# Two transformer layers: neighbourhood attention, gated delta recurrence and mixture of experts

A Trainium2 kernel in raw Bass, and a series of changes to it. Each change is traced through the code, then its result is given.

Each engine runs its own hand-written program inside one `nc.Block`, and semaphores alone order them. The tensor engine numbers its jobs in `job`, raising `for_dve` or `for_act` on the last matmul of each. The vector engine rotates through banks 0 to 3 and the scalar engine through banks 4 to 6. The sync engine streams weight slabs into ring slots, while the pool engine loads attention biases, gathers token rows for each expert and gathers expert results by `idx_row`. Experts run in pairs inside `Fori` loops with room for `CAP` tokens each, and rounds under `If(top > CAP)` handle any overflow.

## The inputs

The reference program's inputs, by name, type and shape:

~~~text
x_prompt: float32 [1, 128, 1024]
x_sample: float32 [1, 256, 1024]
c: float32 [1, 1024]
cache_k: float32 [1, 2, 128, 8, 64]
cache_v: float32 [1, 2, 128, 8, 64]
state_ssm: float32 [1, 2, 2, 4, 128, 128]
c_ctx: float32 [1024]
ada_w: float32 [2, 1024, 6144]
ada_b: float32 [2, 6144]
norm1_g: float32 [2, 1024]
norm2_g: float32 [2, 1024]
w_in: float32 [2, 1024, 3600]
w_out: float32 [2, 1024, 1024]
na_qn_g: float32 [2, 64]
na_kn_g: float32 [2, 64]
na_rpb: float32 [2, 8, 15, 31]
gdn_conv_w: float32 [2, 5, 1536]
gdn_a_log: float32 [2, 2, 4]
gdn_dt_bias: float32 [2, 2, 4]
gdn_norm_g: float32 [2, 128]
moe_w_rg: float32 [2, 1024, 4]
moe_b_rg: float32 [2, 4]
moe_w_re: float32 [2, 1024, 16]
moe_b_re: float32 [2, 16]
moe_w1: float32 [2, 16, 1024, 512]
moe_w3: float32 [2, 16, 1024, 512]
moe_w2: float32 [2, 16, 512, 1024]
~~~

## The kernel

This version passes the check below. Parts that the changes do not touch are left out, as marked.

~~~python
from contextlib import ExitStack
import concourse.bass as bass
import numpy as np
from concourse import mybir
ALU = mybir.AluOpType
ACT = mybir.ActivationFunctionType
F32 = mybir.dt.float32
BF16 = mybir.dt.bfloat16
I32 = mybir.dt.int32
U32 = mybir.dt.uint32
AX = mybir.AxisListType.X
P = 128
D = 1024
KC = D // P
CTX, LAT, PAST = 128, 256, 128
TOK = CTX + LAT
TILES = TOK // P
STREAM = [0, 1, 1]
DEPTH = 2
HEADS, HD = 8, 64
GRID_W, ROWS, NA_KW = 64, LAT // 64, 16
RPB_H, RPB_W = 15, 31
GH, GD = 4, 128
CONV = 5
N_IN = 3600
BA = 4 * GH
EXPERTS, GROUPS, PER = 16, 4, 4
FF = 512
EPS = 1e-6
BIG = 1.0e30
SLAB = 4096
N_ADA, N_WIN, N_OUT, N_MOE = 12, 7, 2, 3 * EXPERTS
PRE = N_ADA + N_WIN + N_OUT
PER_LAYER = PRE + N_MOE
PRE_SLOTS = 5
MOE_SLOTS = [1, 2, 3, 5, 4, 0]
CHUNKS = [(0, 0), (1, 2), (2, 1)]
OUTS = [[0], [], [1, 2]]
N_SMALL = 3 * DEPTH + 7
LEVELS = 7
# ... lines 41 to 85 left out
class Counts:
    def __init__(self):
        self.seen = {}
    def __call__(self, sem, more=1):
        self.seen[sem.name] = self.seen.get(sem.name, 0) + more
        return self.seen[sem.name]
def over(ap, n):
    return ap.unsqueeze(2).broadcast_to([ap.shape[0], ap.shape[1], n])
def heads(ap, n):
    return ap.unsqueeze(1).broadcast_to([ap.shape[0], n, ap.shape[1]])
def flat(a):
    return a.rearrange("p h n -> p (h n)")
def program(nc, x_prompt, x_sample, c, cache_k, cache_v, state_ssm, c_ctx, ada_w, ada_b, norm1_g,
# ... lines 99 to 101 left out
    OVER = (TOK + CAP - 1) // CAP - 1
    ctx = ExitStack()
    with ctx:
        def sb(name, shape, dt=F32):
            return ctx.enter_context(nc.sbuf_tensor(name, shape, dt))
        def sem(name):
            return ctx.enter_context(nc.semaphore(name))
        bank = [ctx.enter_context(nc.psum_tensor(f"bank{i}", [P, 512], F32)) for i in range(8)]
        tok_dram = nc.dram_tensor("tok_dram", [TOK, D], F32, kind="Internal").ap()
        expert_dram = nc.dram_tensor("expert_dram", [(1 + OVER) * EXPERTS * CAP, D], F32, kind="Internal").ap()
# ... lines 112 to 141 left out
        at_now = [0]
        def take(n, reset=None):
            if reset is not None:
                at_now[0] = reset
            at_now[0] += n
            assert at_now[0] <= 19456, at_now[0]
            return arena[:, at_now[0] - n:at_now[0]]
# ... lines 149 to 151 left out
        zg = take(3 * 512).rearrange("p (t n) -> p t n", t=TILES)
        z = take(3 * 512, 6144).rearrange("p (t n) -> p t n", t=TILES)
        v_sb = take(3 * 512).rearrange("p (t n) -> p t n", t=TILES)
        v_past = take(512)
        k_past = take(512)
        qT = take(4 * TOK).rearrange("p (h n) -> p h n", h=4)
        kT = take(4 * 512).rearrange("p (h n) -> p h n", h=4)
        bias = take(2 * 1024).rearrange("p (b h n) -> p b h n", b=2, h=4)
        z_k = take(3 * 512, at_now[0] - 2048).rearrange("p (t n) -> p t n", t=TILES)
        at_now[0] += 512
        scratch = at_now[0]
        sq = take(1024).rearrange("p (b n) -> p b n", b=2)
        take(768)
        p_sb = take(768).rearrange("p (b n) -> p b n", b=2)
        pT = take(768).rearrange("p (b n) -> p b n", b=2)
        o_na = z[:, 0, :]
        SQ0 = scratch
        xn = take(2048, scratch).rearrange("p (b n) -> p b n", b=2)
        CW = 2 + CTX + 2 + 2 + LAT + 2
        CO = CW - 4
        conv_in = take(2 * CW, scratch + 1024).rearrange("p (b n) -> p b n", b=2)
        conv_acc = take(2 * CO).rearrange("p (b n) -> p b n", b=2)
        conv_e = take(CO)
        take(0, 6144)
        gb = [[take(512).rearrange("p (h n) -> p h n", h=GH) for _ in range(11)] for _ in range(2)]
# ... lines 177 to 192 left out
        def sm(n):
            at_small[0] += n
            assert at_small[0] <= 1024
            return small[:, at_small[0] - n:at_small[0]]
        def smt(n):
            return sm(TILES * n).rearrange("p (t n) -> p t n", t=TILES)
# ... lines 199 to 228 left out
        kv_stored = sem("kv_stored")
        conv_in_ready = sem("conv_in_ready")
        conv_ready = sem("conv_ready")
        conv_exp = sem("conv_exp")
        silu_ready = sem("silu_ready")
        zg_in = sem("zg_in")
        gates_x = sem("gates_x")
        gates_e = sem("gates_e")
        gq_normed = sem("gq_normed")
        bias_in = sem("bias_in")
        bias_ready = sem("bias_ready")
        s_ready = sem("s_ready")
        pT_ready = sem("pT_ready")
        pv_done = sem("pv_done")
        o_na_ready = sem("o_na_ready")
        decay_rhs = sem("decay_rhs")
        gsum_ready = sem("gsum_ready")
        gexp_ready = sem("gexp_ready")
        gdn_scaled = sem("gdn_scaled")
        lvl_ready = sem("lvl_ready")
        state_in = sem("state_in")
        state_out = sem("state_out")
        og_ready = sem("og_ready")
        x_ready = sem("x_ready")
        diag_ready = sem("diag_ready")
# ... lines 254 to 271 left out
        def slot(s):
            return ring[:, s, :] if s < PRE_SLOTS else slot5
        def wide(s):
            return slot(s).rearrange("p (k n) -> p k n", k=KC)
        def pre_slot(i):
            return i % PRE_SLOTS
        def pre_arrived(eng, l, i):
            s = pre_slot(i)
            per = len(range(s, PRE, PRE_SLOTS))
            eng.wait_ge(slab_in[s], 16 * (l * per + i // PRE_SLOTS + 1))
        def store_debug(eng, name, ap):
            if debug and name in debug:
                eng.dma_start(debug[name], ap).then_inc(out_stored, 16)
        slab_job = {}
        job = {}
        block = ctx.enter_context(nc.Block())
        @block.tensor
        def _(pe):
            n = Counts()
            jobs = {"dve": 0, "act": 0}
            def dve_bank(*name):
                b = jobs["dve"]
                jobs["dve"] += 1
                job[name] = b + 1
                if b >= 4:
                    pe.wait_ge(dve_emptied, b - 3)
                return bank[b % 4]
# ... lines 299 to 305 left out
            def mm(out, lhsT, rhs, start=True, stop=True):
                return nc.tensor.matmul(out, lhsT, rhs, start=start, stop=stop)
            def tr(out, src, rows_=P):
                return nc.tensor.transpose(out, src, ident[0:rows_, 0:rows_])
            def tr4(b, src):
                for q in range(4):
                    last = tr(b[:, q * P:(q + 1) * P], src[:, q * P:(q + 1) * P])
                return last
# ... lines 314 to 320 left out
            for l in range(DEPTH):
                def mod_cols(i):
                    pe.wait_ge(dve_emptied, job["mod_row", l, i])
                    b = dve_bank("mod_col", l, i)
                    for q in range(4):
                        last = tr(b[:, 2 * q:2 * q + 2], mrow[:, i % 2, q * P:(q + 1) * P], 2)
                    last.then_inc(for_dve, 1)
# ... lines 328 to 346 left out
                def token_major(i, t):
                    w = wide(pre_slot(i))
                    b = act_bank("win", l, i, t)
                    for k in range(KC):
                        last = mm(b[:], hT[:, k, t * P:(t + 1) * P], w[:, k, :], k == 0, k == KC - 1)
                    last.then_inc(for_act, 1)
                    slab_job[l, i] = ("act", jobs["act"])
                for i in range(N_ADA, N_ADA + 3):
                    pre_arrived(pe, l, i)
                    for t in range(TILES):
                        token_major(i, t)
                        if i > N_ADA:
                            pe.wait_ge(zn_ready, n(zn_ready))
                            b = act_bank("qkT", l, i - N_ADA - 1, t)
                            tr4(b, (z, z_k)[i - N_ADA - 1][:, t, :]).then_inc(for_act, 1)
                pe.wait_ge(past_in, 32 * (l + 1))
                b = act_bank("past", l)
                tr4(b, k_past).then_inc(for_act, 1)
                def conv_cols(f):
                    pe.wait_ge(silu_ready, n(silu_ready))
                    b = act_bank("conv_back", l, f)
                    off = (0, CTX + 4, CTX + 4 + P)
                    for t in range(TILES):
                        last = tr(b[:, t * P:(t + 1) * P], conv_acc[:, f % 2, off[t]:off[t] + P])
                    last.then_inc(for_act, 1)
                for f in range(12):
                    i = N_ADA + 3 + f // 4
# ... lines 374 to 377 left out
                    for k in range(KC):
                        last = mm(b[:, 0:TOK], w[:, k, (f % 4) * P:(f % 4 + 1) * P], hT[:, k, :], k == 0, k == KC - 1)
                    last.then_inc(for_act, 1)
                    slab_job[l, i] = ("act", jobs["act"])
                    if f:
# ... lines 383 to 395 left out
                units = [(t, h) for t in range(TILES) for h in range(HEADS)]
                def score(u):
                    t, h = units[u]
                    half = slice(64 * (h % 2), 64 * (h % 2) + 64)
# ... lines 400 to 424 left out
                def mixed_cols(ready, src, *name):
                    pe.wait_ge(ready, n(ready))
                    tr4(act_bank(*name), src).then_inc(for_act, 1)
# ... lines 428 to 441 left out
                for step in range(3):
# ... lines 443 to 492 left out
                    for d in range(2):
                        pe.wait_ge(dve_emptied, job["tu", l, step, LEVELS - 1, d])
                        b = act_bank("wT", l, step, d)
                        for h in range(GH):
                            last = mm(b[:, h * P:(h + 1) * P], gb[d][3][:, h, :], gb[d][4][:, h, :])
                        last.then_inc(for_act, 1)
                    for d in range(2):
                        pe.wait_ge(act_emptied, job["wT", l, step, d])
# ... lines 501 to 526 left out
                def gate_rows(which):
                    for s in range(2):
                        for half in range(2):
                            pe.wait_ge(diag_ready, n(diag_ready))
                            b = dve_bank("gate", l, which, s, half)
                            mm(b[:], ones, silu_a[:, half, :]).then_inc(for_dve, 1)
# ... lines 533 to 550 left out
                for t in range(TILES):
                    for half in range(2):
                        b = act_bank("tok", l, t, half)
                        for q in range(4):
                            last = tr(b[:, q * P:(q + 1) * P], hT[:, 4 * half + q, t * P:(t + 1) * P])
                        last.then_inc(for_act, 1)
                pe.wait_ge(routed, l + 1)
                b = dve_bank("place", l)
# ... lines 559 to 565 left out
                def run_experts(s, slab_sems, first):
                    def tokens(e, j, pair):
                        pe.wait_ge(s["gathered"][j], 16 * (pair + 1))
                        for half in range(2):
                            tr4(bank[half], x_e[:, j, half * 512:(half + 1) * 512]).then_inc(s["transposed"], 1)
                    def up(e, j, pair):
                        w1, w3 = (wide(MOE_SLOTS[3 * j + m]) for m in range(2))
                        pe.wait_ge(s["xT"], e * 2 + 2)
                        pe.wait_ge(slab_sems[3 * j], 16 * (pair + 1))
                        for k in range(KC):
                            last = mm(bank[2 + j][:], xT_e[:, j, k, :], w1[:, k, :], k == 0, k == KC - 1)
                        last.then_inc(s["a_full"], 1)
                        pe.wait_ge(slab_sems[3 * j + 1], 16 * (pair + 1))
                        for k in range(KC):
                            last = mm(bank[4 + j][:], xT_e[:, j, k, :], w3[:, k, :], k == 0, k == KC - 1)
                        last.then_inc(s["b_full"], 1)
                    def down(e, j, pair, first_ever=False):
                        w2 = slot(MOE_SLOTS[3 * j + 2]).rearrange("p (k n) -> p k n", k=4)
                        pe.wait_ge(s["h"], e + 1)
                        tr4(bank[0], h_e[:, j, :]).then_inc(s["hTp"], 1)
                        pe.wait_ge(s["hT"], e + 1)
                        pe.wait_ge(slab_sems[3 * j + 2], 16 * (pair + 1))
                        for half in range(2):
                            if not first_ever:
                                pe.wait_ge(s["y"], e * 2 + half - 1)
                            for k in range(4):
                                last = mm(bank[6 + half][:], hT_e[:, j, k, :], w2[:, k, half * 512:(half + 1) * 512],
                                          k == 0, k == 3)
                            last.then_inc(s["y_full"], 1)
                    for group in range(4):
                        g = first // 4 + group
                        pe.wait_ge(s["sel"], g + 1)
                        if g >= 2:
                            pe.wait_ge(s["list_taken"], g - 1)
                        for e in range(4):
                            for t in range(TILES):
                                last = mm(bank[6 + group % 2][:, 2 * e:2 * e + 2], sel[:, t, e, :], tokid_b[:, t, :],
                                          t == 0, t == TILES - 1)
                        last.then_inc(s["list_full"], 1)
                    pe.wait_ge(s["list_taken"], first // 4 + 4)
                    pair = first // 2
                    tokens(first, 0, pair)
                    up(first, 0, pair)
                    tokens(first + 1, 1, pair)
                    up(first + 1, 1, pair)
                    down(first, 0, pair, first == 0)
                    with pe.Fori(1, EXPERTS // 2) as i:
                        e = i * 2 + first
                        tokens(e, 0, i + pair)
                        up(e, 0, i + pair)
                        down(e - 1, 1, i + (pair - 1))
                        tokens(e + 1, 1, i + pair)
                        up(e + 1, 1, i + pair)
                        down(e, 0, i + pair)
                    down(first + EXPERTS - 1, 1, pair + EXPERTS // 2 - 1)
                    pe.wait_ge(s["y"], 2 * (first + EXPERTS))
# ... lines 622 to 631 left out
        def _(sp):
# ... lines 633 to 640 left out
            def expert_slabs(i, l):
                for j in range(2):
                    e = l * EXPERTS + 2 * i + j
                    yield moe_w1.rearrange("l e (k p) n -> p (l e) k n", p=P)[:, bass.ds(e, 1)]
                    yield moe_w3.rearrange("l e (k p) n -> p (l e) k n", p=P)[:, bass.ds(e, 1)]
                    yield moe_w2.rearrange("l e (k p) n -> p (l e) k n", p=P)[:, bass.ds(e, 1)]
            def put(s, src, done):
                dst = slot(s).rearrange("p (o k n) -> p o k n", o=1, k=src.shape[2])
                sp.dma_start(dst, src).then_inc(done, 16)
            def slab_done(l, i):
                who, no = slab_job[l, i]
                sp.wait_ge(for_dve if who == "dve" else for_act, no)
            def moe_done(s, m, e):
                e = e + m // 3
                if m % 3 == 2:
                    sp.wait_ge(s["y_full"], e * 2 + 2)
                else:
                    sp.wait_ge(s["a_full"] if m % 3 == 0 else s["b_full"], e + 1)
            def store_y(s, e, rel, j, offset):
                sp.wait_ge(s["y"], e * 2 + 2)
                dst = expert_dram.rearrange("(e r) n -> r e n", r=CAP)[:, bass.ds(rel + offset * EXPERTS, 1)]
                sp.dma_start(dst, y_e[0:CAP, j, :].unsqueeze(1)).then_inc(s["y_stored"][j], 16)
            for l in range(DEPTH):
                for i in range(PRE):
                    if i >= PRE_SLOTS:
                        slab_done(l, i - PRE_SLOTS)
                    elif l:
                        moe_done(es, MOE_SLOTS.index(i), l * EXPERTS - 2)
                    if i < N_ADA:
                        src = ada_w[l].rearrange("(k p) n -> p k n", p=P)[:, :, i * 512:(i + 1) * 512]
                    elif i < N_ADA + N_WIN:
                        j = i - N_ADA
                        src = w_in[l].rearrange("(k p) n -> p k n", p=P)[:, :, j * 512:(j + 1) * 512]
# ... lines 674 to 677 left out
                for m, src in enumerate(expert_slabs(0, l)):
                    s = MOE_SLOTS[m]
                    if s == 5:
                        sp.wait_ge(for_act, job["og", l, 2])
                    else:
                        slab_done(l, max(i for i in range(PRE) if pre_slot(i) == s))
# ... lines 684 to 695 left out
                with sp.If(top > CAP):
                    for again in range(OVER):
                        for m, src in enumerate(expert_slabs(0, l)):
                            if again:
                                moe_done(spare[l], m, again * EXPERTS - 2)
                            else:
                                moe_done(es, m, (l + 1) * EXPERTS - 2)
                            put(MOE_SLOTS[m], src, spare_in[l][m])
                        with sp.Fori(1, EXPERTS // 2) as i:
                            for m, src in enumerate(expert_slabs(i, l)):
                                moe_done(spare[l], m, i * 2 + (again * EXPERTS - 2))
                                put(MOE_SLOTS[m], src, spare_in[l][m])
                                if m % 3 == 2:
                                    j = m // 3
                                    store_y(spare[l], i * 2 + (again * EXPERTS - 2 + j), i * 2 + (j - 2), j,
                                            again + 1)
                        for j in range(2):
                            store_y(spare[l], (again + 1) * EXPERTS - 2 + j, EXPERTS - 2 + j, j, again + 1)
                    for m in range(6):
                        moe_done(spare[l], m, OVER * EXPERTS - 2)
            sp.wait_ge(x_ready, TILES * 2 * DEPTH)
            sp.dma_start(y_prompt[0], x[:, 0, :]).then_inc(out_stored, 16)
            sp.dma_start(y_sample.rearrange("b (t p) n -> p (b t) n", p=P), x[:, 1:3, :]).then_inc(out_stored, 16)
            sp.wait_ge(out_stored, 32 + 16 * len(debug or ()))
            sp.wait_ge(kv_stored, 32 * DEPTH)
            sp.wait_ge(state_out, 32 * DEPTH)
            for b in range(2):
                sp.wait_ge(es["y_stored"][b], 16 * DEPTH * EXPERTS // 2)
        @block.scalar
        def _(act):
            n = Counts()
            def filled(*name):
                act.wait_ge(for_act, job[name])
                return bank[4 + (job[name] - 1) % 3]
            def link(ins):
                ins.then_inc(act_step, 1)
                act.wait_ge(act_step, n(act_step))
            def f(out, in_, func=ACT.Copy, **kw):
                return nc.scalar.activation(out, in_, func, **kw)
# ... lines 735 to 740 left out
            for dst, src in (
# ... lines 742 to 744 left out
                    (gate_c[:, :, 1, :], gdn_dt_bias.rearrange("l d h -> l (d h)"))):
                act.dma_start(dst, src.unsqueeze(0).broadcast_to([P] + list(src.shape))).then_inc(weights_in, 16)
            act.wait_ge(consts_in, 16)
            eps, one = tab("eps"), ones[:, 0:1]
            act.wait_ge(dve_emptied, job["cols",])
            f(silu_c[:], cols[:, 2, 0:16], ACT.Exp, scale=-1.0).then_inc(c_exp, 1)
            def inverse_root(dst, src, scale):
                act.wait_ge(ln_asked, n(ln_asked))
                link(f(dst, src, ACT.Ln, scale=scale, bias=eps))
                f(dst, dst, ACT.Exp, scale=-0.5).then_inc(rs_ready, 1)
            def norm(l, which):
                buf = (xn, xn2)[which - 1]
# ... lines 757 to 767 left out
            for l in range(DEPTH):
# ... lines 769 to 781 left out
                def qk_cols(which, t):
                    b = filled("qkT", l, which, t)
                    dst = (qT, kT)[which]
                    f(dst[:, :, t * P:(t + 1) * P], b[:].rearrange("p (h n) -> p h n", h=4)).then_inc(act_emptied, 1)
                for which in range(3):
                    for t in range(TILES):
# ... lines 788 to 793 left out
                b = filled("past", l)
                f(kT[:, :, TOK:512], b[:].rearrange("p (h n) -> p h n", h=4)).then_inc(act_emptied, 1)
                act.wait_ge(pads_ready, l + 1)
                def conv_finish(c):
# ... lines 798 to 801 left out
                    b = filled("conv_back", l, c)
                    f(gq[:, :, c // 4, c % 4, :], b[:, 0:TOK].rearrange("p (t n) -> p t n", t=TILES)).then_inc(act_emptied, 1)
                for c in range(12):
                    b = filled("conv", l, c)
                    if c >= 2:
                        act.wait_ge(conv_ready, 12 * l + c - 1)
                    f(conv_in[:, c % 2, 2:2 + CTX], b[:, 0:CTX])
                    f(conv_in[:, c % 2, CTX + 6:CTX + 6 + LAT], b[:, CTX:TOK]).then_inc(act_emptied, 1)
                    if c:
                        conv_finish(c - 1)
# ... lines 812 to 823 left out
                def probs(u):
                    t, h = divmod(u, HEADS)
                    keys = CTX if t == 0 else LAT + PAST
                    b = filled("score", l, u)
                    act.wait_ge(s_ready, 24 * l + u + 1)
                    f(p_sb[:, u % 2, 0:keys], b[:, 0:keys], ACT.Exp, bias=neg_max[:, t, h:h + 1],
                      accum_out=row_sum[:, t, h:h + 1]).then_inc(act_emptied, 1)
                def probs_T(u):
                    keys = CTX if u < HEADS else LAT + PAST
                    b = filled("probs", l, u)
                    if l or u >= 2:
                        act.wait_ge(pv_done, 24 * l + u - 1)
                    f(pT[:, u % 2, 0:keys], b[:, 0:keys]).then_inc(act_emptied, 1)
                def mixed_T(name, t, k0):
                    b = filled(name, l, t)
                    f(hT[:, k0:k0 + 4, t * P:(t + 1) * P], b[:].rearrange("p (k n) -> p k n", k=4)).then_inc(act_emptied, 1)
# ... lines 840 to 847 left out
                for step in range(3):
# ... lines 849 to 853 left out
                    for d in range(2):
                        for m, dst in enumerate((8, 10, 9, 5)):
                            b = filled("gT", l, step, d, m)
                            f(flat(gb[d][dst]), b[:]).then_inc(act_emptied, 1)
                    for level in range(1, LEVELS):
                        for d in range(2):
# ... lines 860 to 874 left out
                def run_experts(s, first):
                    def tokens_T(e, j, first_ever=False):
                        for half in range(2):
                            act.wait_ge(s["transposed"], e * 2 + half + 1)
                            if not first_ever:
                                act.wait_ge(s["b_full"], e - 1)
                            f(xT_e[:, j, 4 * half:4 * half + 4, :],
                              bank[half][:].rearrange("p (k n) -> p k n", k=4)).then_inc(s["xT"], 1)
                    def silu(e, j, first_ever=False):
                        act.wait_ge(s["a_full"], e + 1)
                        if not first_ever:
                            act.wait_ge(s["h"], e - 1)
                        f(silu_a[:, j, :], bank[2 + j][:], ACT.Silu).then_inc(s["silu"], 1)
                    def h_T(e, j):
                        act.wait_ge(s["hTp"], e + 1)
                        f(hT_e[:, j, :, :], bank[0][:].rearrange("p (k n) -> p k n", k=4)).then_inc(s["hT"], 1)
                    tokens_T(first, 0, first == 0)
                    silu(first, 0, first == 0)
                    tokens_T(first + 1, 1, first == 0)
                    silu(first + 1, 1, first == 0)
                    h_T(first, 0)
                    with act.Fori(1, EXPERTS // 2) as i:
                        e = i * 2 + first
                        tokens_T(e, 0)
                        silu(e, 0)
                        h_T(e - 1, 1)
                        tokens_T(e + 1, 1)
                        silu(e + 1, 1)
                        h_T(e, 0)
                    h_T(first + EXPERTS - 1, 1)
# ... lines 905 to 911 left out
        def _(dve):
# ... lines 913 to 915 left out
            def filled(*name):
                assert job[name] == last_job[0] + 1, name
                last_job[0] += 1
                dve.wait_ge(for_dve, job[name])
                return bank[(job[name] - 1) % 4]
            def link(ins):
                ins.then_inc(dve_step, 1)
                dve.wait_ge(dve_step, n(dve_step))
            def tt(out, a, b, op=ALU.mult):
                return vec.tensor_tensor(out, a, b, op)
            def ts(out, a, s1, s2=None, op0=ALU.mult, op1=None):
                if op1 is None:
                    return vec.tensor_scalar(out, a, s1, None, op0)
                return vec.tensor_scalar(out, a, s1, s2, op0, op1)
            def stt(out, a, s, b, op0, op1):
                return vec.scalar_tensor_tensor(out, a, s, b, op0, op1)
# ... lines 932 to 953 left out
            for l in range(DEPTH):
                def mod_cols(i):
                    b = filled("mod_col", l, i)
                    tt(mod[:, 4 * i:4 * i + 4, :], b[:, 0:8].rearrange("p (q s) -> p q s", s=2),
                       over(cols[:, 0, 48 * l + 4 * i:48 * l + 4 * i + 4], 2), ALU.add).then_inc(dve_emptied, 1)
# ... lines 959 to 992 left out
                def silu(c):
                    acc = conv_acc[:, c % 2, :]
                    dve.wait_ge(conv_exp, 12 * l + c + 1)
                    link(ts(conv_e, conv_e, 1.0, op0=ALU.add))
                    link(vec.reciprocal(conv_e, conv_e))
                    tt(acc, acc, conv_e).then_inc(silu_ready, 1)
# ... lines 999 to 1031 left out
                for t in range(TILES):
# ... lines 1033 to 1045 left out
                    for s in range(2):
                        v = gq[:, t, s].rearrange("p h (a b n) -> p h a b n", a=2, b=2)
                        tmp = sq8.rearrange("p h (c n) -> p (h c) n", c=4)
                        for a in range(2):
# ... lines 1050 to 1058 left out
                            if s and a:
                                ins.then_inc(gq_normed, 1)
                            else:
                                link(ins)
                def maxima(u):
                    t, h = divmod(u, HEADS)
                    keys = CTX if t == 0 else LAT + PAST
                    dve.wait_ge(for_act, job["score", l, u])
                    b = bank[4 + (job["score", l, u] - 1) % 3]
                    vec.tensor_reduce(neg_max[:, t, h:h + 1], b[:, 0:keys], AX, ALU.max, negate=True).then_inc(s_ready, 1)
                def outputs(t):
                    dve.wait_ge(pv_done, 24 * l + 8 * (t + 1))
                    if t:
                        dve.wait_ge(for_act, job["o_na", l, t - 1])
                    link(vec.reciprocal(row_sum[:, t, :], row_sum[:, t, :]))
                    tt(o_na.rearrange("p (h n) -> p h n", h=HEADS), bank[7][:].rearrange("p (h n) -> p h n", h=HEADS),
# ... lines 1075 to 1080 left out
                incl = [tab("le"), tab("ge")]
                dve.wait_ge(for_act, job["o_na", l, 2])
                for step in range(3):
                    for d in range(2):
# ... lines 1085 to 1098 left out
                    for d in range(2):
                        for name, dst in (("qk", 9), ("kk", 10)):
                            b = filled(name, l, step, d)
                            tt(gb[d][dst], b[:].rearrange("p (h n) -> p h n", h=GH), gb[d][1]).then_inc(dve_emptied, 1)
                    for d in range(2):
                        dve.wait_ge(lvl_ready, 42 * l + 14 * step + d + 1)
# ... lines 1105 to 1136 left out
                    for t in OUTS[step]:
# ... lines 1138 to 1140 left out
                        if t == 2:
                            dve.wait_ge(for_act, job["og", l, 1])
                        link(tt(tmp, acc3, acc3))
                        vec.reduce_sum(oss, tmp, AX).then_inc(ln_asked, 1)
# ... lines 1145 to 1151 left out
                for j in range(N_OUT):
                    for t in range(TILES):
# ... lines 1154 to 1158 left out
                        if j:
                            ins.then_inc(x_ready, 1)
                        else:
                            link(ins)
# ... lines 1163 to 1166 left out
                dve.wait_ge(dve_emptied, job["router", l])
                def best(one_hot, top, values):
                    link(vec.reduce_max(top, values, AX))
                    link(tt(one_hot, values, over(top, 4), ALU.is_equal))
                    link(tt(one_hot, one_hot, heads(tab("first"), TILES)))
                    link(vec.reduce_max(t3, one_hot, AX))
                    link(tt(one_hot, one_hot, over(t3, 4), ALU.is_equal))
# ... lines 1174 to 1201 left out
                link(stt(t16, heads(tab("row0"), TILES), float(CAP), place, ALU.mult, ALU.add))
                for again in range(1, OVER + 1):
                    link(ts(shifted, place, float(again * CAP), float((EXPERTS - 1) * CAP), ALU.is_ge, ALU.mult))
                    link(tt(t16, t16, shifted, ALU.add))
                for c_ in range(2):
                    link(tt(choice[:, :, c_, :], choice[:, :, c_, :], t16))
                    link(vec.reduce_sum(rowf[:, :, c_], choice[:, :, c_, :], AX))
                link(vec.tensor_copy(idx_row[:], rowf))
                link(ts(place, place, 1.0, op0=ALU.add))
                link(tt(place, place, chosen))
                link(ts(place, place, -1.0, op0=ALU.add))
                def run_experts(s, first, offset):
                    def link(ins):
                        ins.then_inc(s["step"], 1)
                        dve.wait_ge(s["step"], n(s["step"]))
                    link(ts(shifted, place, -float(offset), op0=ALU.add))
                    for group in range(4):
                        g = first // 4 + group
                        if g:
                            dve.wait_ge(s["list_full"], g)
                        for t in range(TILES):
                            ins = tt(sel[:, t, :, :], heads(tab("slot"), 4),
                                     over(shifted[:, t, 4 * group:4 * group + 4], P), ALU.is_equal)
                        ins.then_inc(s["sel"], 1)
                        dve.wait_ge(s["list_full"], g + 1)
                        link(vec.tensor_copy(pair_f, bank[6 + group % 2][:, 0:8]))
                        pf = pair_f.rearrange("p (e c) -> p e c", c=2)
                        stt(idx[:, 4 * group:4 * group + 4], pf[:, :, 1], float(P), pf[:, :, 0],
                            ALU.mult, ALU.add).then_inc(s["list_taken"], 1)
                        dve.wait_ge(s["list_taken"], g + 1)
                    def product(e, j, first_ever=False):
                        dve.wait_ge(s["silu"], e + 1)
                        dve.wait_ge(s["b_full"], e + 1)
                        if not first_ever:
                            dve.wait_ge(s["hTp"], e - 1)
                        tt(h_e[:, j, :], silu_a[:, j, :], bank[4 + j][:]).then_inc(s["h"], 1)
                    def result(e, j, pair, first_ever=False):
                        for half in range(2):
                            dve.wait_ge(s["y_full"], e * 2 + half + 1)
                            if not first_ever:
                                dve.wait_ge(s["y_stored"][j], 16 * pair)
                            vec.tensor_copy(y_e[:, j, half * 512:(half + 1) * 512], bank[6 + half][:]).then_inc(s["y"], 1)
                    pair = first // 2
                    product(first, 0, first == 0)
                    product(first + 1, 1, first == 0)
                    result(first, 0, pair, first == 0)
                    with dve.Fori(1, EXPERTS // 2) as i:
                        e = i * 2 + first
                        product(e, 0)
                        result(e - 1, 1, i + (pair - 1))
                        product(e + 1, 1)
                        result(e, 0, i + pair)
                    result(first + EXPERTS - 1, 1, pair + EXPERTS // 2 - 1)
                run_experts(es, l * EXPERTS, 0)
                top = dve.value_load(most[0:1, 0:1])
                with dve.If(top > CAP):
                    for again in range(OVER):
                        run_experts(spare[l], again * EXPERTS, (again + 1) * CAP)
                gate_rows(l, 2, 5)
                dve.wait_ge(dve_emptied, job["gate", l, 2, 1, 1])
                for t in range(TILES):
                    dve.wait_ge(y_in[t], 32 * (l + 1))
                    a, b_ = y_first[:, t, :], y_second[:, t, :]
                    link(ts(a, a, w_tok[:, t, 0:1]))
                    link(stt(a, b_, w_tok[:, t, 1:2], a, ALU.mult, ALU.add))
# ... lines 1267 to 1269 left out
        def _(pool):
            n = Counts()
            gp = nc.gpsimd
            def link(ins):
                ins.then_inc(pool_step, 1)
                pool.wait_ge(pool_step, n(pool_step))
            def tt(out, a, b, op=ALU.mult):
                return gp.tensor_tensor(out, a, b, op)
            pool.wait_ge(consts_in, 16)
            for l in range(DEPTH):
# ... lines 1280 to 1282 left out
                pool.dma_start(v_past, cache_v[0, l].rearrange("s h d -> s (h d)")).then_inc(past_in, 16)
                pool.wait_ge(dve_emptied, job["norm", l, 1, 2, 1])
                gp.memset(conv_in, 0.0).then_inc(pads_ready, 1)
                pool.wait_ge(zn_ready, 6 * l + 4)
                pool.dma_start(new_k[0, l].rearrange("s h d -> s (h d)"), z_k[:, 0, :]).then_inc(kv_stored, 16)
                pool.wait_ge(act_emptied, job["win", l, N_ADA + 2, 0])
                pool.dma_start(new_v[0, l].rearrange("s h d -> s (h d)"), v_sb[:, 0, :]).then_inc(kv_stored, 16)
                pool.wait_ge(kv_stored, 32 * (l + 1))
                pool.wait_ge(for_act, job["qkT", l, 1, 2])
                for lot in range(4):
                    t, h4 = 1 + lot // 2, lot % 2
                    if lot >= 2:
                        pool.wait_ge(for_act, job["score", l, 8 * (t - 1) + 4 * h4 + 3])
                    for row in range(2):
                        q_row = 2 * (t - 1) + row
                        for h in range(4):
                            at = ((l * HEADS + 4 * h4 + h) * RPB_H + 7 - q_row) * RPB_W + NA_KW - GRID_W
                            src = bass.AP(na_rpb.tensor, at, [[1, GRID_W], [RPB_W, ROWS], [1, GRID_W]])
                            dst = bias[row * GRID_W:(row + 1) * GRID_W, h4, h, :].rearrange("p (r n) -> p r n", r=ROWS)
                            pool.dma_start(dst, src).then_inc(bias_in, 16)
                    pool.wait_ge(bias_in, 128 * (4 * l + lot + 1))
                    tt(bias[:, h4], bias[:, h4], heads(tab("window").rearrange("p r n -> p (r n)"), 4),
                       ALU.add).then_inc(bias_ready, 1)
                pool.wait_ge(for_act, job["o_na", l, 2])
                for d in range(2):
                    gp.memset(state[d], 0.0).then_inc(state_zero, 1)
                pool.wait_ge(gq_normed, 3 * l + 3)
                incl = [tab("le"), tab("ge")]
                for step in range(3):
# ... lines 1312 to 1321 left out
                    for level in range(LEVELS):
                        for d in range(2):
# ... lines 1324 to 1327 left out
                            else:
                                pool.wait_ge(for_act, job["at", l, step, level - 1, d])
                            tt(gb[d][0], gb[d][10], heads(tab("levels")[:, d, level, :], GH)).then_inc(lvl_ready, 1)
                    if step == 0:
# ... lines 1332 to 1336 left out
                            pool.dma_start(state[d], state_ssm[0, l, d].rearrange("h k v -> k h v")).then_inc(state_in, 16)
                for t in range(TILES):
                    pool.wait_ge(act_emptied, job["tok", l, t, 1])
                    pool.dma_start(tok_dram[t * P:(t + 1) * P, :], tok_sb[:, t, :]).then_inc(tok_stored, 16)
                pool.wait_ge(tok_stored, 48 * (l + 1))
                def run_experts(s, first):
                    pool.wait_ge(s["list_taken"], first // 4 + 4)
                    def gather(e, rel, j, first_ever=False):
                        if not first_ever:
                            pool.wait_ge(s["transposed"], e * 2 - 2)
                        gp.tensor_copy(idx_now[:, j:j + 1], idx[:, bass.ds(rel, 1)]).then_inc(s["idx_copied"], 1)
                        pool.wait_ge(s["idx_copied"], e + 1)
                        pool.sem_inc(s["gathering"])
                        pool.indirect_dma_start(
                            out=x_e[:, j, :], out_offset=None, in_=tok_dram,
                            in_offset=bass.IndirectOffsetOnAxis(ap=idx_now[:, j:j + 1], axis=0)).then_inc(s["gathered"][j], 16)
                    gather(first, 0, 0, first == 0)
                    gather(first + 1, 1, 1, first == 0)
                    with pool.Fori(1, EXPERTS // 2) as i:
                        gather(i * 2 + first, i * 2, 0)
                        gather(i * 2 + (first + 1), i * 2 + 1, 1)
                run_experts(es, l * EXPERTS)
                for b in range(2):
                    pool.wait_ge(es["y_stored"][b], 16 * (l + 1) * EXPERTS // 2)
                def gather_rows(rows_):
                    for t in range(TILES):
                        for c_, dst in enumerate((y_first, y_second)):
                            pool.indirect_dma_start(
                                out=dst[:, t, :], out_offset=None, in_=expert_dram[0:rows_, :],
                                in_offset=bass.IndirectOffsetOnAxis(ap=idx_row[:, t, c_:c_ + 1], axis=0)
                            ).then_inc(y_in[t], 16)
                pool.wait_ge(counted, l + 1)
                top = pool.value_load(most[0:1, 0:1])
                with pool.If(top > CAP):
                    for again in range(OVER):
                        run_experts(spare[l], again * EXPERTS)
                    for b in range(2):
                        pool.wait_ge(spare[l]["y_stored"][b], 16 * OVER * EXPERTS // 2)
                    gather_rows((1 + OVER) * EXPERTS * CAP)
                with pool.If(top < CAP + 1):
                    gather_rows(EXPERTS * CAP)
_INS = ["x_prompt", "x_sample", "c", "cache_k", "cache_v", "state_ssm", "c_ctx", "ada_w", "ada_b", "norm1_g",
        "norm2_g", "w_in", "w_out", "na_qn_g", "na_kn_g", "na_rpb", "gdn_conv_w", "gdn_a_log", "gdn_dt_bias",
        "gdn_norm_g", "moe_w_rg", "moe_b_rg", "moe_w_re", "moe_b_re", "moe_w1", "moe_w3", "moe_w2"]
_OUTS = [(1, CTX, D), (1, LAT, D), (1, DEPTH, CTX, HEADS, HD), (1, DEPTH, CTX, HEADS, HD),
         (1, DEPTH, 2, GH, GD, GD)]
def kernel(**inputs):
    import concourse.bacc as _bacc
    from concourse.bass_utils import run_bass_kernel_spmd as _run
    nc = _bacc.Bacc("TRN2", target_bir_lowering=False, num_devices=1)
    where, tables = constants()
    arrays, args = {}, []
    for name in _INS:
        a = np.ascontiguousarray(inputs[name])
        arrays[f"in_{name}_dram"] = a
        args.append(nc.dram_tensor(f"in_{name}_dram", a.shape, mybir.dt.from_np(a.dtype), kind="ExternalInput").ap())
    arrays["in_tables_dram"] = tables
    args.append(nc.dram_tensor("in_tables_dram", tables.shape, F32, kind="ExternalInput").ap())
    for i, shape in enumerate(_OUTS):
        args.append(nc.dram_tensor(f"out_{i}_dram", shape, F32, kind="ExternalOutput").ap())
# ... lines 1397 to 1400 left out
~~~

## The check

Each version is built for the chip and then run in the instruction-level simulator with its race detector on. The run must end, and the outputs must be finite and agree with the reference within bounds. A version can fail by a data race (a PSUM bank conflict among them), a semaphore race, a deadlock, NaN or inf, wrong values, a read of memory that it has not written, or a refusal by the build. The simulator fills memory that was never written with NaN and refuses most reads of bytes that still belong to an earlier tile.

## Change 1, to the kernel above

~~~diff
--- before.py
+++ after.py
@@ -1292,7 +1292,7 @@
                 for lot in range(4):
                     t, h4 = 1 + lot // 2, lot % 2
                     if lot >= 2:
-                        pool.wait_ge(for_act, job["score", l, 8 * (t - 1) + 4 * h4 + 3])
+                        pool.wait_ge(s_ready, 24 * l + 8 * (t - 1) + 4 * h4 + 4)
                     for row in range(2):
                         q_row = 2 * (t - 1) + row
                         for h in range(4):
~~~

The change makes the pool engine wait on a count of `s_ready`, instead of the `score` job on `for_act`, before it refills `bias[:, h4]` for the later lots. Two things are to be checked: whether that `s_ready` count implies that every `score` matmul reading the old `bias[:, h4]` has finished, and whether `maxima` can reach that count without the `bias_ready` increment that follows the wait.

Lot 2 has `t` = 2 and `h4` = 0, so it waits for `24 * l + 12`; lot 3 waits for `24 * l + 16`. `maxima(u)` waits for `job["score", l, u]` on `for_act` and then raises `s_ready` once, 24 times per layer. The vector queue is strict FIFO, so a count of `24 * l + 12` means that `maxima(11)` has finished. Its wait had seen the increment attached to score 11's matmul, and the Trainium skill's TensorE page states that matmuls complete in program order. Units 8 to 11 are tile 1, heads 0 to 3, the users of lot 0 in `bias[:, 0]`; units 12 to 15 use lot 1 in `bias[:, 1]`. Both old contents are finished with when their counts arrive.

Lots 0 and 1 skip the wait because of `if lot >= 2`. Units 0 to 7 are tile 0, which no lot serves; units 8 to 11 need lot 0, and units 12 to 15 need lot 1. Lot 2 serves units 16 to 19 and lot 3 units 20 to 23. `outputs(0)` on the vector engine waits for `pv_done` at `24 * l + 8`, supplied by units 0 to 7. Neither count depends on the increment of `bias_ready` behind it.

Verdict: it passes the check.

Result: the version passed the check.

## Change 2, to the kernel above

~~~diff
--- before.py
+++ after.py
@@ -1211,9 +1211,6 @@
                 link(tt(place, place, chosen))
                 link(ts(place, place, -1.0, op0=ALU.add))
                 def run_experts(s, first, offset):
-                    def link(ins):
-                        ins.then_inc(s["step"], 1)
-                        dve.wait_ge(s["step"], n(s["step"]))
                     link(ts(shifted, place, -float(offset), op0=ALU.add))
                     for group in range(4):
                         g = first // 4 + group
~~~

The change deletes the local `link` in the vector engine's `run_experts`, so its calls use the outer `link` and count on `dve_step` instead of `s["step"]`. Two things are to be checked: whether the `dve_step` values counted by `n` match the increments executed on both outcomes of `dve.If(top > CAP)`, and whether no wait elsewhere depends on `s["step"]`.

Each `run_experts` calls `link` five times: once for `shifted` and once per group for `pair_f`. With the local helper gone, those calls reach the outer `link`, whose target `n(dve_step)` is counted while the program is traced. `run_experts(es, l * EXPERTS, 0)` always executes, so its five increments match its five targets.

The calls inside `with dve.If(top > CAP):` are traced too, `OVER` of them per layer. `CAP` is at most 128, as `y_e[0:CAP, j, :]` shows, so `OVER` is at least 2 and the trace adds at least ten to the target. When `top` stays within `CAP`, none of those instructions run and `dve_step` gains nothing.

The deleted helper both raised and awaited `s["step"]`, so that wait leaves with its increment. The break is after the branch. An outer link there, such as `link(ts(a, a, w_tok[:, t, 0:1]))`, awaits a value `5 * OVER` above what the executed links can supply. The later links that would raise `dve_step` stand behind that wait on the same in-order queue. Layer 0's remaining `x_ready` increments stay behind it too, so engines needing the finished `x` stop as well: a deadlock.

Verdict: it deadlocks.

Result: the version deadlocked.

~~~text
DeadlockException: Deadlock detected!
simulate(): machine quiescent with 17 timeline(s) still parked — deadlock:
  core 0 I-11458: parked on SemWait { wait: SyncWait { sync_type: semaphore, id: 153, ant_name: Some("x_ready"), wait_mode: sem_ge_imm, wait_value: Some(6), wait_reg: None }, receive_overhead_ns: 8 }
  core 0 I-3033: parked on SemWait { wait: SyncWait { sync_type: semaphore, id: 108, ant_name: Some("dve_emptied"), wait_mode: sem_ge_imm, wait_value: Some(163), wait_reg: None }, receive_overhead_ns: 12 }
  core 0 I-6278: parked on SemWait { wait: SyncWait { sync_type: semaphore, id: 107, ant_name: Some("for_dve"), wait_mode: sem_ge_imm, wait_value: Some(166), wait_reg: None }, receive_overhead_ns: 0 }
[cut]
~~~

## Change 3, to the kernel above

~~~diff
--- before.py
+++ after.py
@@ -1245,12 +1245,15 @@
                     product(first, 0, first == 0)
                     product(first + 1, 1, first == 0)
                     result(first, 0, pair, first == 0)
-                    with dve.Fori(1, EXPERTS // 2) as i:
+                    def two_experts(i, first_ever=False):
                         e = i * 2 + first
                         product(e, 0)
-                        result(e - 1, 1, i + (pair - 1))
+                        result(e - 1, 1, i + (pair - 1), first_ever)
                         product(e + 1, 1)
                         result(e, 0, i + pair)
+                    two_experts(1, first == 0)
+                    with dve.Fori(2, EXPERTS // 2) as i:
+                        two_experts(i)
                     result(first + EXPERTS - 1, 1, pair + EXPERTS // 2 - 1)
                 run_experts(es, l * EXPERTS, 0)
                 top = dve.value_load(most[0:1, 0:1])
~~~

The change peels the first iteration of the vector engine's expert loop into a call of `two_experts(1, first == 0)`, which passes `first_ever` to `result`, and starts `Fori` at 2. Two things are to be checked: whether the `y_stored[1]` wait skipped when `first` is 0 is not needed to protect `y_e`, and whether the peeled call and the loop handle every expert once, in the order of the tensor engine.

For `first` = 0 and `i` = 1, the old loop called `result(1, 1, 0)`, whose wait was `s["y_stored"][1]` at `16 * 0`. A count of zero is met at once, so the skipped wait held nothing back. In layer 0 this is also the first time that `result` writes `y_e[:, 1]`. For `spare[l]`, the pool engine waits for both `es["y_stored"][b]` before its gathers, and `s["gathered"]` leads through `tokens`, `up`, `product` and `down` to `result`, so the earlier stores have landed. In layer 1, `first` is 16 and `pair` is 8; `first_ever` is false and the wait is 128, the eight odd stores of layer 0.

Relative to `first`, the prologue does products 0 and 1 and result 0. The peeled call does product 2, result 1, product 3, result 2. `dve.Fori(2, EXPERTS // 2)` runs six trips, giving products 4 to 15 and results 3 to 14, and the last line does result 15. That is sixteen of each. The tensor engine issues `up(e)`, `down(e - 1)`, `up(e + 1)`, `down(e)` per trip, which matches product and result one for one.

Verdict: it passes the check.

Result: the version passed the check.
